# A change to a kernel

A Trainium2 kernel in Tile. Each change is traced through the code before it is run; then its result is given, and at the end why.

## The inputs

From the reference program:

~~~python
D_MODEL = 1024
BATCH = 1
SEQ = 512
DEPTH = 2
DEC_BATCH = 8
DEC_SEQ = 8
PAST_LEN = 4096
PAGE_SIZE = 128
N_AB = (DEPTH + 1) // 2
N_C = DEPTH // 2
RMS_EPS = 1e-6
LN_EPS = 1e-5
RET_HEADS = 4
RET_DK = 128
RET_DV = 128
RET_WIDTH = RET_HEADS * RET_DV
RET_CHUNK = 128
ROPE_BASE = 10000.0
GM_GROUPS = 4
GM_GROUP_DIM = 128
GM_WIDTH = GM_GROUPS * GM_GROUP_DIM
GM_CHUNK = 128
AB_SPLITS = [RET_HEADS * RET_DK, 2 * RET_HEADS * RET_DK, 2 * RET_HEADS * RET_DK + RET_WIDTH,
             2 * RET_HEADS * RET_DK + 2 * RET_WIDTH, 2 * RET_HEADS * RET_DK + 2 * RET_WIDTH + GM_WIDTH]
AB_IN = 2 * RET_HEADS * RET_DK + 2 * RET_WIDTH + 2 * GM_WIDTH
AB_OUT = RET_WIDTH + GM_WIDTH
SWA_HEADS = 16
SWA_KV_HEADS = 2
SWA_HD = 64
SWA_GROUP = SWA_HEADS // SWA_KV_HEADS
WINDOW = 128
SWA_SPLITS = [SWA_HEADS * SWA_HD, (SWA_HEADS + SWA_KV_HEADS) * SWA_HD]
SWA_IN = (SWA_HEADS + 2 * SWA_KV_HEADS) * SWA_HD
SWA_OUT = SWA_HEADS * SWA_HD
D_FF = 4 * D_MODEL
def setup_inputs(seed: int = 0) -> dict:
    key = jax.random.key(seed)
    ks = jax.random.split(key, 24)
    f32 = jnp.float32
    nrm = lambda k, shape, scale: jax.random.normal(k, shape, f32) * scale
    return {
        "x_prompt": nrm(ks[0], (BATCH, SEQ, D_MODEL), 1.0),
        "x_sample": nrm(ks[1], (DEC_BATCH, DEC_SEQ, D_MODEL), 1.0),
        "state_ret": nrm(ks[2], (N_AB, DEC_BATCH, RET_HEADS, RET_DK, RET_DV), 1.0),
        "cache_swa_k": nrm(ks[3], (N_C, DEC_BATCH, WINDOW, SWA_KV_HEADS, SWA_HD), 1.0),
        "cache_swa_v": nrm(ks[4], (N_C, DEC_BATCH, WINDOW, SWA_KV_HEADS, SWA_HD), 1.0),
        "norm_mix": 1.0 + nrm(ks[5], (DEPTH, D_MODEL), 0.05),
        "norm_mlp": 1.0 + nrm(ks[6], (DEPTH, D_MODEL), 0.05),
        "norm_final": 1.0 + nrm(ks[7], (D_MODEL,), 0.05),
        "ab_w_in": nrm(ks[8], (N_AB, D_MODEL, AB_IN), D_MODEL ** -0.5),
        "ab_w_s": nrm(ks[9], (N_AB, GM_GROUPS, GM_CHUNK, GM_CHUNK), GM_CHUNK ** -0.5),
        "ab_b_s": 1.0 + nrm(ks[10], (N_AB, GM_GROUPS, GM_CHUNK), 0.1),
        "ab_ln_g": 1.0 + nrm(ks[11], (N_AB, GM_GROUPS, GM_GROUP_DIM), 0.05),
        "ab_ln_b": nrm(ks[12], (N_AB, GM_GROUPS, GM_GROUP_DIM), 0.05),
        "ab_w_o": nrm(ks[13], (N_AB, AB_OUT, D_MODEL), AB_OUT ** -0.5),
        "swa_w_qkv": nrm(ks[14], (N_C, D_MODEL, SWA_IN), D_MODEL ** -0.5),
        "swa_b_qkv": nrm(ks[15], (N_C, SWA_IN), 0.02),
        "swa_sinks": nrm(ks[16], (N_C, SWA_HEADS), 0.5),
        "swa_w_o": nrm(ks[17], (N_C, SWA_OUT, D_MODEL), SWA_OUT ** -0.5),
        "swa_b_o": nrm(ks[18], (N_C, D_MODEL), 0.02),
        "mlp_w_up": nrm(ks[19], (DEPTH, D_MODEL, D_FF), D_MODEL ** -0.5),
        "mlp_w_down": nrm(ks[20], (DEPTH, D_FF, D_MODEL), D_FF ** -0.5),
    }
def setup_inputs(seed=0):
    import zlib
    import numpy as np
    out = dict(_drawn_inputs(seed))
    spreads = {}
    factors = {'swa_sinks': 8.0, 'swa_b_o': 4.74}
    for name, (base, spread) in spreads.items():
        noise = np.random.default_rng([zlib.crc32(name.encode()), seed]).standard_normal(out[name].shape)
        drawn = base * np.exp(spread * noise) if base else spread * noise
        out[name] = __import__('jax').numpy.asarray(drawn.astype(out[name].dtype))
    for name, factor in factors.items():
        out[name] = (out[name] * factor).astype(out[name].dtype)
    return out
~~~

## The kernel

This version passes the check below. Parts that the changes do not touch are left out, as marked.

~~~python
from contextlib import ExitStack
import numpy as np
import concourse.bacc as bacc
import concourse.bass as bass
import concourse.tile as tile
from concourse import mybir
from concourse.bass_utils import run_bass_kernel_spmd
from concourse._compat import with_exitstack
F32 = mybir.dt.float32
F32R = mybir.dt.float32r
AF = mybir.ActivationFunctionType
ALU = mybir.AluOpType
AX = mybir.AxisListType
PSUM = bass.MemoryType.PSUM
P = 128
D = 1024
KC = D // P
NP = 512
NS = 64
T = NP + NS
TH = T // 2
NB = NP // P
DB = 8
DL = 8
NH = 4
W = 128
FB = 8
PAST = 4096
SCALE_R = 128 ** -0.5
SCALE_S = 64 ** -0.5
RMS_EPS = 1e-6
LN_EPS = 1e-5
MINF = -1e30
NW = 21
NW1 = 26
NSB = 4
NK = 9
NW_ = 6
LATE = 5
LOG_G = np.log1p(-np.exp2(-5.0 - np.arange(NH, dtype=np.float32))).astype(np.float32)
def pow_g(h, e):
    return np.exp(LOG_G[h] * np.asarray(e, np.float32)).astype(np.float32)
def consts0():
    out, where = [], {}
    def put(name, a):
        a = np.asarray(a, np.float32)
        full = np.zeros((P, a.shape[1]), np.float32)
        full[: a.shape[0]] = a
        where[name] = (sum(x.shape[1] for x in out), a.shape[1])
        out.append(full)
    inv = (10000.0 ** (-np.arange(64, dtype=np.float64) / 64)).astype(np.float32)
    pos = np.concatenate([np.arange(NP), np.tile(PAST + np.arange(DL), DB)]).astype(np.float32)
# ... lines 53 to 60 left out
    row = [np.concatenate([pow_g(h, i + 1), np.tile(pow_g(h, np.arange(DL) + 1.0), DB)]) * sc for h in range(NH)]
# ... lines 62 to 66 left out
    same = (t[None, :] // DL == t[:, None] // DL) & (ds >= 0)
# ... lines 68 to 74 left out
def consts1():
# ... lines 76 to 85 left out
    for name, a in (("band", band), ("cache", cache), ("new", new)):
        where[name] = (off, a.shape[1])
        off += a.shape[1]
        parts.append(np.where(a, 0.0, MINF).astype(np.float32))
    return np.concatenate(parts, axis=1), where
C0, C0W, ROT = consts0()
C1, C1W = consts1()
COL = {"mix0": 0, "mlp0": 8, "mix1": 16, "mlp1": 24, "fin": 32, "b_o": 40, "b_qkv": 48, "sink_s": 58}
NCOL = 59
UNIT = ("P1", "P5", "P6", "P2", "P7", "P3", "P4")
SUMS = {"P1": "s1", "P5": "s2", "P2": "s3", "P6": "s4"}
FIRST_UNIT = ("P1", "P2", "P3", "P5", "P6", "P4", "P7")
@with_exitstack
def hybrid_step(ctx: ExitStack, tc: tile.TileContext, a, o):
    nc = tc.nc
    keep = ctx.enter_context(tc.tile_pool(name="keep", bufs=1))
    wp = ctx.enter_context(tc.tile_pool(name="wp", bufs=3))
    ps = ctx.enter_context(tc.tile_pool(name="ps", bufs=2, space=PSUM))
    def halves(ap):
        return ap.rearrange("p (a b) -> p a b", a=2)
    def half(hf):
        return slice(hf * TH, (hf + 1) * TH)
    def acc_tile():
        return ps.tile([P, 2, 512], F32, name="acc", tag="acc", bufs=2)
    def m_tile(name="m"):
        return ps.tile([P, 512], F32, name=name, tag="m", bufs=4)
    def ks(name, dt=F32):
        return keep.tile([P, T], dt, name=name, tag="ks", bufs=NK)
    eps_r = keep.tile([P, 1], F32, name="eps_r")
    nc.gpsimd.memset(eps_r, RMS_EPS)
    gfin = keep.tile([P, KC], F32, name="gfin")
    warm = keep.tile([P, 1], F32, name="warm")
    nc.scalar.activation(out=warm, in_=eps_r, func=AF.Abs_reciprocal_sqrt)
    cols = keep.tile([P, NCOL], F32, name="cols")
    nc.scalar.dma_start(out=cols, in_=a["cols"])
    bq8 = keep.tile([P, KC], F32, name="bq8")
    nc.gpsimd.tensor_scalar(out=bq8, in0=cols[:, COL["b_qkv"]:COL["b_qkv"] + KC], scalar1=SCALE_S, scalar2=None,
                            op0=ALU.mult)
    nc.gpsimd.tensor_scalar(out=gfin, in0=cols[:, COL["fin"]:COL["fin"] + KC], scalar1=-0.5, scalar2=None,
                            op0=ALU.mult)
    h, first = [], []
    for c in range(KC):
        t = keep.tile([P, T], F32, name=f"h{c}")
        nc.sync.dma_start(out=t, in_=a["xT"][c])
        h.append(t)
        if c % 2 == 0:
            raw = wp.tile([P, 512], F32, name="rawf", tag="raw", bufs=3)
            nc.sync.dma_start(out=raw, in_=a["w_first"][c // 2])
            first.append(raw)
    idle = ks("idle")
    nc.vector.memset(idle, 0.0)
    cold = m_tile("cold")
    for _ in range(9):
        nc.tensor.matmul(cold[:, 0:P], lhsT=idle[:, 0:P], rhs=idle[:, 0:P], start=True, stop=True)
    ident = keep.tile([P, P], F32, name="ident")
# ... lines 141 to 143 left out
    ones_d = keep.tile([P, P], F32, name="ones_d")
    nc.gpsimd.memset(ones_d, 1.0 / D)
    ones_dr = keep.tile([P, P], F32R, name="ones_dr")
    nc.gpsimd.tensor_copy(out=ones_dr, in_=ones_d)
    w_in, w_qkv = a["w_in"], a["w_qkv"]
    Q, K, V, G, U, GV = ([w_in[4 * j + i] for i in range(4)] for j in range(6))
    order = [V[1], Q[0], K[1], Q[1], V[2], K[2], Q[2], V[3], K[3], Q[3], *GV, *G, *U]
    jobs = [(("left", "right")[j], i) for i in range(len(order)) for j in range(2)]
    spare = []
    def add_pieces(aps):
        for ap in aps:
            jobs.extend([("left", len(order)), ("right", len(order))])
            order.append(ap)
    def add_unit(pair, first):
        jobs.extend((n, len(order)) for n in (FIRST_UNIT if first else UNIT))
        order.extend(pair)
    def add_units(w):
        for m in range(KC // 2):
            add_unit([w[m, i] for i in range(2)], m == 0)
            if m % 2:
                spare.append(len(order) - 1)
    def mlp_order(l, last):
        up, dn = a[f"w_up{l}"], a[f"w_dn{l}"]
        for r in range(32 // FB):
            add_pieces([up[r * FB + f] for f in range(FB)])
            for m in range(KC // 2):
                if last and r == 32 // FB - 1 and m == KC // 2 - 1:
                    add_pieces([dn[r, m, i] for i in range(2)])
                    continue
                add_unit([dn[r, m, i] for i in range(2)], m == 0)
                if m % 2:
                    spare.append(len(order) - 1)
    add_units(a["w_o0"])
    mlp_order(0, False)
    add_pieces([w_qkv[j] for j in (8, 9, 0, 1, 2, 3, 4, 5, 6, 7)])
    add_pieces([a["w_o1"][c] for c in range(KC)])
    mlp_order(1, True)
    raws, parts, owed, spare_open = [], [], [], [False]
    used, done, summed = [0], [0], [0]
    sums, sum_pool = {}, [None]
    def split_into(src, hi, lo, eng=None):
        nc.scalar.copy(out=hi, in_=src)
        (eng or nc.vector).tensor_tensor(out=lo, in0=src, in1=hi.bitcast(F32), op=ALU.subtract)
    def load_to(n):
        while len(raws) < min(n, len(order)):
            if len(raws) in spare:
                raw = sum_pool[0].tile([P, 1024], F32, name="raw", tag="q", bufs=1)
            else:
                raw = wp.tile([P, 1024], F32, name="raw", tag="raw", bufs=3)
            nc.sync.dma_start(out=raw, in_=order[len(raws)].rearrange("p k c -> p (k c)"))
            raws.append(raw)
    def load_free():
        while len(raws) < len(order):
            n = len(raws)
            if n in spare:
                free = spare_open[0] and all(i < done[0] for i in spare if i < n)
            else:
                same = [i for i in range(n) if i not in spare]
                free = len(same) < 3 or same[-3] < done[0]
            if not free:
                break
            load_to(n + 1)
    def blocks_of(i):
        load_to(i + 2)
        return {"a11": raws[i][:, 0:512], "a12": raws[i][:, 512:1024],
                "a21": raws[i + 1][:, 0:512], "a22": raws[i + 1][:, 512:1024]}
    def total(k, i):
        if (k, i) not in sums:
            b = blocks_of(i)
            x, y = {"s1": ("a21", "a22"), "s2": ("s1", "a11"), "s3": ("a21", "a11"), "s4": ("s2", "a12")}[k]
            x = b[x] if x in b else total(x, i)
            sums[k, i] = sum_pool[0].tile([P, 512], F32, name=k, tag="sum", bufs=4)
            nc.vector.tensor_tensor(out=sums[k, i], in0=x, in1=b[y], op=ALU.add)
        return sums[k, i]
    SOURCE = {"P1": "a11", "P2": "a12", "P4": "a22", "P5": "s1", "P6": "s2", "P7": "s3", "P3": "s4"}
    def prepare():
        n, i = jobs[len(parts)]
        if n in ("left", "right"):
            load_to(i + 1)
            src = raws[i][:, 0:512] if n == "left" else raws[i][:, 512:1024]
        else:
            src = blocks_of(i).get(SOURCE[n])
            src = total(SOURCE[n], i) if src is None else src
        hi, lo = (wp.tile([P, 512], F32R, name=t, tag=t, bufs=NW_) for t in ("whi", "wlo"))
        nc.scalar.copy(out=hi, in_=src)
        owed.append((src, hi, lo, n, i))
        parts.append((hi, lo))
    def split_high(n):
        while len(parts) < min(n, len(jobs)):
            prepare()
    def split_low(n=1):
        for _ in range(min(n, len(owed))):
            src, hi, lo, n_, i = owed.pop(0)
            nc.vector.tensor_tensor(out=lo, in0=src, in1=hi.bitcast(F32), op=ALU.subtract)
            if n_ == "P2":
                total("s4", i)
                total("s3", i)
            if n_ in ("right", "P2", "P4"):
                done[0] = i + (2 if n_ == "P4" else 1)
    def split_to(n):
        while len(parts) < min(n, len(jobs)):
            prepare()
            split_low(len(owed))
    def ahead_to(n):
        n = min(n, len(jobs))
        while len(parts) < n or owed:
            while summed[0] < min(len(parts) + 2, len(jobs)):
                job, i = jobs[summed[0]]
                k = SUMS.get(job)
                if k:
                    total(k, i)
                summed[0] += 1
            if len(parts) < n:
                prepare()
            split_low()
        load_free()
    def take(n):
        i = used[0]
        used[0] += n
        split_to(i + n)
        return parts[i:i + n]
    def pieces(n, ahead=1):
        i = used[0]
        split_to(i + 2 * n + 2 * ahead)
        load_to(done[0] + 2)
        return take(2 * n)
    def block(outs, w, x, sides, start, stop):
        for si, (w_, x_) in enumerate(((w[0], x[0]), (w[0], x[1]), (w[1], x[0]))):
            for hf, out in zip(sides, outs):
                nc.tensor.matmul(out, lhsT=w_, rhs=x_[:, hf if isinstance(hf, slice) else half(hf)],
                                 start=(start and si == 0), stop=(stop and si == 2))
    def product(out, w, x, ks_, start, stop, by_block=False):
        pairs = ((0, 0), (0, 1), (1, 0))
        if by_block:
            steps = [(k, s) for k in ks_ for s in ((0, 0), (1, 0), (0, 1))]
        else:
            steps = [(k, s) for s in pairs for k in ks_]
        for n, (k, (wi, xi)) in enumerate(steps):
            nc.tensor.matmul(out, lhsT=w[wi][:, k * P:(k + 1) * P], rhs=x(k)[xi], start=(start and n == 0),
                             stop=(stop and n == len(steps) - 1), skip_group_check=True)
    def cut(piece, k):
        return [w[:, (k % 4) * P:(k % 4 + 1) * P] for w in piece[k // 4]]
    def gemm(xs, outs=None, sides=(0, 1), mid=None, ahead=1):
        n = len(xs)
        view = None
        if outs is None:
            acc = acc_tile()
            outs, view = [acc[:, hf, 0:TH] for hf in range(2)], acc[:, :, 0:TH]
        got = pieces(n // 8, ahead)
        for k in range(n):
            for fn in (mid or {}).get(k, ()):
                fn()
            block(outs, cut(got, k), xs[k], sides, k == 0, k == n - 1)
        return view
    slot = [0]
    due = {}
    def later(d, fn):
        due.setdefault(slot[0] + d, []).append(fn)
    def stages():
        for fn in due.pop(slot[0], []):
            fn()
        slot[0] += 1
    def drain():
        while due:
            stages()
    def chunk(xs, evac):
        evac(gemm(xs))
        stages()
    def newton(x, r0, out):
        nc.vector.tensor_tensor(out=x, in0=x, in1=r0, op=ALU.mult)
        nc.vector.tensor_scalar(out=x, in0=x, scalar1=-0.5, scalar2=1.5, op0=ALU.mult, op1=ALU.add)
        nc.vector.tensor_tensor(out=out, in0=x, in1=r0, op=ALU.mult)
    def two_parts(sq, temp):
        hi, lo = temp("sqh", F32R), temp("sql", F32R)
        split_into(sq, hi, lo)
        return hi, lo
    def mean_rsqrt(ones_r, sq, out, temp, parts_=None):
        hi, lo = parts_ or two_parts(sq, temp)
        r0, x = temp("rs0"), temp("rsx")
        for hf in range(2):
            ms = m_tile("ms")
            nc.tensor.matmul(ms[:, 0:TH], lhsT=ones_r, rhs=hi[:, half(hf)], start=True, stop=False)
            nc.tensor.matmul(ms[:, 0:TH], lhsT=ones_r, rhs=lo[:, half(hf)], start=False, stop=True)
            nc.scalar.activation(out=r0[:, half(hf)], in_=ms[:, 0:TH], func=AF.Abs_reciprocal_sqrt, bias=eps_r)
            nc.vector.scalar_tensor_tensor(out=x[:, half(hf)], in0=ms[:, 0:TH], scalar=RMS_EPS, in1=r0[:, half(hf)],
                                           op0=ALU.add, op1=ALU.mult)
        newton(x, r0, out)
    class Norm:
        def __init__(self, gcol):
            self.gcol, self.xs, self.ssq = gcol, [], None
        def chunk(self, c, eng=None):
            self.operands(c)
            self.square(c, eng=eng)
        def operands(self, c):
            g = cols[:, self.gcol + c:self.gcol + c + 1]
            hi = keep.tile([P, T], F32R, name="xhi", tag="xhi", bufs=KC)
            lo = keep.tile([P, T], F32R, name="xlo", tag="xlo", bufs=KC)
            nc.scalar.activation(out=hi, in_=h[c], func=AF.Copy, scale=g)
            nc.vector.scalar_tensor_tensor(out=lo, in0=h[c], scalar=g, in1=hi.bitcast(F32),
                                           op0=ALU.mult, op1=ALU.subtract)
            self.xs.append((hi, lo))
        def square(self, c, pool=False, add=True, eng=None):
            sq = ks("ssq" if c == 0 else "sq")
            if pool:
                nc.gpsimd.tensor_tensor(out=sq, in0=h[c], in1=h[c], op=ALU.mult)
            else:
                nc.scalar.activation(out=sq, in_=h[c], func=AF.Square)
            if not add:
                return sq
            if c == 0:
                self.ssq = sq
            else:
                (eng or nc.gpsimd).tensor_tensor(out=self.ssq, in0=self.ssq, in1=sq, op=ALU.add)
        def finish(self, parts_=None):
            self.rstd = ks("rstd")
            mean_rsqrt(ones_dr, self.ssq, self.rstd, ks, parts_)
            self.rv = halves(self.rstd)
    def add_residual(dc, view, bias=None):
        hv = halves(h[dc])
        if bias is None:
            nc.vector.tensor_tensor(out=hv, in0=view, in1=hv, op=ALU.add)
        else:
            nc.vector.scalar_tensor_tensor(out=hv, in0=view, scalar=bias, in1=hv, op0=ALU.add, op1=ALU.add)
    def mlp(norm, nxt):
        with tc.tile_pool(name="mlp", bufs=2) as mp:
            sum_pool[0] = mp
            with tc.manual_schedule(engines={mybir.EngineType.DVE, mybir.EngineType.Activation}):
                left = rounds_of(norm, nxt, mp)
            if nxt is None:
                last_unit(*left)
    class Closing(Norm):
        def operands(self, c):
            pass
    def rounds_of(norm, nxt, mp):
        rounds, closing = 32 // FB, Closing(COL["fin"])
        def up():
            acc, got = acc_tile(), take(2)
            for k in range(KC):
                block([acc[:, hf, 0:TH] for hf in range(2)], cut(got, k), norm.xs[k], (0, 1), k == 0, k == KC - 1)
            ahead_to(used[0] + NW_ - 2)
            return acc[:, :, 0:TH]
        def flat(v):
            return v.rearrange("p a b -> p (a b)")
        for r in range(rounds):
            acts, firsts = [], []
            for p in range(FB // 2):
                q = mp.tile([P, 8, TH], F32, name="q", tag="q", bufs=1)
                hi = mp.tile([P, 7, TH], F32R, name="ahi", tag="ahi", bufs=FB // 2)
                lo = mp.tile([P, 7, TH], F32R, name="alo", tag="alo", bufs=FB // 2)
                for j in range(2):
                    view = up()
                    if r == 0 and p == 0 and j == 0:
                        norm.finish()
                    t = mp.tile([P, T], F32, name="t", tag="t")
                    nc.vector.scalar_tensor_tensor(out=halves(t), in0=view, scalar=0.0, in1=norm.rv,
                                                   op0=ALU.max, op1=ALU.mult)
                    if p == FB // 2 - 1 and j == 1:
                        ahead_to(used[0] + NW_ - 1)
                    seg = slice(2 * j, 2 * j + 2)
                    nc.scalar.activation(out=flat(q[:, seg]), in_=t, func=AF.Square)
                def two(s0, s1):
                    nc.scalar.copy(out=hi[:, s0 - 1:s1 - 1], in_=q[:, s0:s1])
                    nc.vector.tensor_tensor(out=lo[:, s0 - 1:s1 - 1], in0=q[:, s0:s1],
                                            in1=hi.bitcast(F32)[:, s0 - 1:s1 - 1], op=ALU.subtract)
                b12 = q[:, 0]
                combine(*(q[:, i] for i in range(8)))
                two(1, 4)
                two(4, 8)
                acts.append([[t_[:, i] for i in range(7)] for t_ in (hi, lo)])
                if nxt is None and r == rounds - 1:
                    bh, bl = (mp.tile([P, TH], F32R, name=n, tag=n, bufs=FB // 2) for n in ("b12h", "b12l"))
                    split_into(b12, bh, bl)
                    firsts.append((bh, bl))
            between = []
            spare_open[0] = True
            for m in range(KC // 2):
                if r == rounds - 1 and m == KC // 2 - 1 and nxt is None:
                    break
                down_unit(acts, m, m == 0, between, nxt or closing)
                between = [2 * m, 2 * m + 1] if r == rounds - 1 else []
            spare_open[0] = False
        if nxt is None:
            for c in between:
                closing.chunk(c, nc.vector)
        return acts, firsts, closing
    def combine(b12, b11, b22, b21, t1, t2, t3, t4):
        nc.vector.tensor_tensor(out=t1, in0=b11, in1=b12, op=ALU.subtract)
        nc.vector.scalar_tensor_tensor(out=t2, in0=t1, scalar=-1.0, in1=b22, op0=ALU.mult, op1=ALU.subtract)
        nc.vector.tensor_tensor(out=t3, in0=b22, in1=b12, op=ALU.subtract)
        nc.vector.scalar_tensor_tensor(out=t4, in0=t2, scalar=-1.0, in1=b21, op0=ALU.mult, op1=ALU.subtract)
    def down_unit(acts, m, first, between, nxt, fresh=False):
        operand = {"P1": 0, "P2": 2, "P3": 1, "P5": 3, "P6": 4, "P7": 5, "P4": 6}
        row1, row2 = h[2 * m], h[2 * m + 1]
        both = acc_tile()
        x, v = both[:, 0, 0:TH], both[:, 1, 0:TH]
        n2, n1 = slice(0, TH), slice(TH, T)
        def bank(name):
            return m_tile(name)[:, 0:TH]
        def run(n, out, start, stop=True, ks_=range(4), w=None, ahead=NW_ - 1):
            w = w or take(1)[0]
            product(out, w, lambda k: [t[operand[n]] for t in acts[k]], ks_, start, stop, m == KC // 2 - 1)
            if ahead:
                ahead_to(used[0] + ahead)
        def to_h(row, cols_, src, op):
            nc.vector.tensor_tensor(out=row[:, cols_], in0=row[:, cols_], in1=src, op=op)
        def shared(src):
            to_h(row1, n2, src, ALU.add)
            to_h(row2, n2, src, ALU.subtract)
# ... lines 452 to 482 left out
        nc.scalar.copy(out=y, in_=x)
# ... lines 484 to 490 left out
        nc.scalar.copy(out=z, in_=x)
# ... lines 492 to 496 left out
        w_ = bank("w")
        nc.scalar.copy(out=w_, in_=z)
# ... lines 499 to 516 left out
    def output_units(acts, nxt):
        between, spare_open[0] = [], True
        for m in range(KC // 2):
            down_unit(acts, m, m == 0, between, nxt, m == 0)
            between = [2 * m, 2 * m + 1]
        spare_open[0] = False
    def last_unit(acts, firsts, closing):
# ... lines 524 to 526 left out
        def factor(side, last):
            ms = m_tile("msf")[:, 0:TH]
            nc.tensor.matmul(ms, lhsT=ones_d, rhs=ssq[:, side], start=True, stop=False)
            nc.tensor.matmul(ms, lhsT=ones_d, rhs=last, start=False, stop=True)
            r0, x, r = (ks(n)[:, 0:TH] for n in ("rs0", "rsx", "rsf"))
            nc.scalar.activation(out=r0, in_=ms, func=AF.Abs_reciprocal_sqrt, bias=eps_r)
            nc.vector.scalar_tensor_tensor(out=x, in0=ms, scalar=RMS_EPS, in1=r0, op0=ALU.add, op1=ALU.mult)
            nc.vector.tensor_tensor(out=x, in0=x, in1=r0, op=ALU.mult)
            nc.vector.scalar_tensor_tensor(out=r, in0=x, scalar=-3.0, in1=r0, op0=ALU.add, op1=ALU.mult)
            return r
        def write(side, r, chunks):
            for c in chunks:
                src = h[c][:, side]
                dst = ys[c - c0][:, side] if c >= c0 else src
                nc.vector.scalar_tensor_tensor(out=dst, in0=src, scalar=gfin[:, c:c + 1], in1=r,
                                               op0=ALU.mult, op1=ALU.mult)
                queue = nc.scalar if side.start and c % 2 else nc.sync
                queue.dma_start(out=o["y"][:, c, side], in_=dst)
        def sums(hf, j, ssq):
            side = half(hf)
            hv = h[c0 + j][:, side]
            nc.vector.tensor_tensor(out=hv, in0=dn[hf, j], in1=hv, op=ALU.add)
            sq = ks("sqf")[:, 0:TH]
            nc.scalar.activation(out=sq, in_=hv, func=AF.Square)
            if j == 0:
                nc.gpsimd.tensor_tensor(out=ssq[:, side], in0=ssq[:, side], in1=sq, op=ALU.add)
            return sq
        dn, r0 = {}, None
        for hf in range(2):
# ... lines 556 to 568 left out
    def mixer0(norm, nxt):
        with tc.tile_pool(name="mx0", bufs=2) as wide, ExitStack() as early:
            mp = early.enter_context(tc.tile_pool(name="mx0e", bufs=2))
            def w(name, dt=F32):
                return wide.tile([P, T], dt, name=name, tag="w", bufs=NW)
            def con(name):
                off, wd = C0W[name]
                return cst[:, off:off + wd]
            accs = [acc_tile() for _ in range(2)]
            rest = []
            for c in range(KC):
# ... lines 580 to 582 left out
                if c % 2 == 0:
                    hi = wp.tile([P, 512], F32R, name="whf", tag="whi", bufs=NW_)
                    lo = wp.tile([P, 512], F32R, name="wlf", tag="wlo", bufs=NW_)
# ... lines 586 to 604 left out
            cst = mp.tile([P, C0.shape[1]], F32, name="cst", bufs=1)
# ... lines 606 to 615 left out
            ones_v = mp.tile([P, P], F32R, name="ones_v", bufs=1)
            nc.gpsimd.tensor_scalar(out=ones_v, in0=ones_d, scalar1=float(D // P), scalar2=None, op0=ALU.mult)
            eps_l = mp.tile([P, 1], F32, name="eps_l", bufs=1)
# ... lines 619 to 636 left out
            def rest_of(first, rest, src, make):
                hi, lo = make("ohi", F32R), make("olo", F32R)
                split_into(src, hi, lo)
                for i in range(2):
                    first.append(halves(hi)[:, i])
                    rest.append(halves(lo)[:, i])
            def rotary(view, out):
                t1, t2 = w("t1"), w("t2")
                nc.vector.tensor_tensor(out=halves(t1), in0=view, in1=halves(cosr), op=ALU.mult)
                nc.vector.tensor_tensor(out=halves(t2[0:64]), in0=view[64:128], in1=halves(sinr[64:128]), op=ALU.mult)
                nc.vector.tensor_tensor(out=halves(t2[64:128]), in0=view[0:64], in1=halves(sinr[0:64]), op=ALU.mult)
                nc.gpsimd.tensor_tensor(out=out, in0=t1, in1=t2, op=ALU.add)
            def to_tokens(src):
                tp, tq = m_tile("tp"), m_tile("tq")
                for n in range(NB):
                    nc.tensor.transpose(out=tp[:, n * P:(n + 1) * P], in_=src[:, n * P:(n + 1) * P], identity=ident)
                nc.tensor.transpose(out=tq[0:NS, 0:P], in_=src[:, NP:T], identity=ident)
                return tp, tq
            vts, kts, kTs, qTs, s0s, ons = {}, {}, {}, {}, {}, {}
            def v_out(hd, view):
# ... lines 657 to 663 left out
                def tokens():
# ... lines 665 to 667 left out
                    vs = mp.tile([NS, P], F32, name="vs", tag="vs")
                    nc.scalar.copy(out=vs, in_=tq[0:NS, 0:P])
                    vms = []
                    v2 = [mp.tile([P, P], F32R, name=n_, tag=n_) for n_ in ("v2h", "v2l")]
# ... lines 672 to 676 left out
                    for i in range(2):
                        vm = mp.tile([P, DB, P], F32R, name=f"vm{i}", bufs=1)
# ... lines 679 to 683 left out
            def k_out(hd, view):
                kT = kTs[hd] = w("kT")
                rotary(view, kT)
                def tokens():
                    tp, tq = to_tokens(kT)
                    kt = w("kt")[:, 0:NP].rearrange("p (n c) -> p n c", n=NB)
                    nc.scalar.activation(out=kt, in_=tp, func=AF.Copy, scale=con("kdec")[:, hd:hd + 1])
                    ks_ = mp.tile([NS, P], F32, name="ks_", tag="ks_")
                    nc.scalar.activation(out=ks_, in_=tq[0:NS, 0:P], func=AF.Copy,
                                         scale=con("kdecs")[0:NS, hd:hd + 1])
                    k2 = mp.tile([P, P], F32R, name="k2", tag="k2")
                    nc.scalar.copy(out=k2[0:NS], in_=ks_)
                    nc.vector.tensor_tensor(out=k2[NS:P], in0=ks_, in1=k2.bitcast(F32)[0:NS], op=ALU.subtract)
                    kts[hd] = kt, k2
                later(1, tokens)
            def q_out(hd, view):
                s0 = s0s[hd] = mp.tile([P, DB, P], F32, name="s0", tag="s0")
                nc.sync.dma_start(out=s0, in_=a["s0"][hd])
                qT = qTs[hd] = w("qT")
                rotary(view, qT)
                qd = w("qd")
                dec = con("qdec")[:, hd * (P + NS):(hd + 1) * (P + NS)]
                nc.gpsimd.tensor_tensor(out=qd[:, 0:NP].rearrange("p (n i) -> p n i", n=NB),
                                        in0=qT[:, 0:NP].rearrange("p (n i) -> p n i", n=NB),
                                        in1=dec[:, None, 0:P].broadcast_to([P, NB, P]), op=ALU.mult)
                nc.gpsimd.tensor_tensor(out=qd[:, NP:T], in0=qT[:, NP:T], in1=dec[:, P:P + NS], op=ALU.mult)
                later(1, lambda: scores(hd, qd))
            def scores(hd, qd):
# ... lines 712 to 729 left out
                cxs = mp.tile([P, 2, P], F32, name="cxs", tag="cxs")
# ... lines 731 to 735 left out
                sds = mp.tile([NS, NS], F32, name="sds", tag="sds")
# ... lines 737 to 744 left out
                later(1, lambda: mix(hd, qd, sd, sds, st, cxs))
            def mix(hd, qd, sd, sds, st, cxs):
                s0 = s0s[hd]
                (vt, vs, vms), (kt, k2) = vts[hd], kts[hd]
                g8 = float(pow_g(hd, DL))
                oT = w("oT")
                op_ = m_tile("op")
                for n in range(NB):
                    s_ = slice(n * P, (n + 1) * P)
                    nc.tensor.matmul(op_[:, s_], lhsT=vt[:, n, :], rhs=sd[:, n, :], start=True, stop=(n == 0))
                    if n > 0:
                        nc.tensor.matmul(op_[:, s_], lhsT=st[:, n - 1, :], rhs=qd[:, s_], start=False, stop=True)
                os_ = m_tile("os")
                nc.tensor.matmul(os_[:, 0:NS], lhsT=vs, rhs=sds, start=True, stop=False)
                for grp in range(2):
                    nc.tensor.matmul(os_[:, 32 * grp:32 * (grp + 1)], lhsT=cxs[:, grp, :], rhs=con("sel"),
                                     start=False, stop=(grp == 1))
                nc.scalar.copy(out=oT[:, 0:NP], in_=op_)
                nc.scalar.copy(out=oT[:, NP:T], in_=os_[:, 0:NS])
                for hf in range(2):
                    bs = slice(hf * 4, (hf + 1) * 4)
                    kvs = m_tile("kvs")
                    for i in range(2):
                        nc.tensor.matmul(kvs, lhsT=k2, rhs=vms[i][:, bs, :], start=(i == 0), stop=(i == 1))
                    nc.vector.scalar_tensor_tensor(out=s0[:, bs, :].rearrange("p b v -> p (b v)"),
                                                   in0=s0[:, bs, :].rearrange("p b v -> p (b v)"),
                                                   scalar=g8, in1=kvs, op0=ALU.mult, op1=ALU.add)
                nc.sync.dma_start(out=o["ret_s"][:, hd].rearrange("b d v -> d b v"), in_=s0)
                osq = w("osq")
                nc.scalar.activation(out=osq, in_=oT, func=AF.Square)
                osq_parts = two_parts(osq, w)
                def normalise():
                    ro = w("ro")
                    mean_rsqrt(ones_v, osq, ro, w, osq_parts)
                    nc.gpsimd.tensor_tensor(out=oT, in0=oT, in1=ro, op=ALU.mult)
                    ons[hd] = oT
                later(1, normalise)
            def gate_out(hd, view):
                gz = w("gz")
                nc.vector.tensor_tensor(out=halves(gz), in0=view, in1=rv, op=ALU.mult)
                nc.scalar.activation(out=gz, in_=gz, func=AF.Silu)
                nc.vector.tensor_tensor(out=gz, in0=gz, in1=ons[hd], op=ALU.mult)
                keep_out(hd, gz)
            oms = {}
            def gv_out(g, view):
                gz = w("gvz")
                nc.vector.tensor_tensor(out=halves(gz), in0=view, in1=rv, op=ALU.mult)
                nc.scalar.activation(out=gz, in_=gz, func=AF.Gelu)
                later(1, lambda: layernorm(g, gz))
            def layernorm(g, gz):
                tp, tq = to_tokens(gz)
                blocks = [(P, tp[:, n * P:(n + 1) * P]) for n in range(NB)] + [(NS, tq[0:NS, 0:P])]
                mv = mp.tile([P, NB + 1, 2], F32, name="mv", tag="mv")
                nc.gpsimd.memset(mv, 1.0)
                for n, (rows_, src) in enumerate(blocks):
                    bst = mp.tile([P, 6], F32, name="bst", tag="bst", bufs=4)
# ... lines 801 to 803 left out
                r0, x, rl = (mp.tile([P, NB + 1], F32, name=n_, tag=n_) for n_ in ("rl0", "rlx", "rl"))
# ... lines 805 to 807 left out
                gvn = mp.tile([P, NB + 1, P], F32, name="gvn", tag="gvn", bufs=3)
# ... lines 809 to 835 left out
            def u_out(g, view):
                gu = w("gu")
                nc.vector.tensor_tensor(out=halves(gu), in0=view, in1=rv, op=ALU.mult)
                nc.scalar.activation(out=gu, in_=gu, func=AF.Gelu)
                nc.vector.tensor_tensor(out=gu, in0=gu, in1=oms[g], op=ALU.mult)
                keep_out(4 + g, gu)
# ... lines 842 to 852 left out
            for hd in (2, 3):
                if hd == 3:
                    rows = mp.tile([P, 3 * 512], F32, name="rows", bufs=1)
# ... lines 856 to 860 left out
            for g in range(4):
                chunk(xs, lambda v: gv_out(g, v))
                if g == 0:
                    wst = mp.tile([P, NH, P], F32, name="wst", bufs=1)
                    nc.sync.dma_start(out=wst, in_=a["wst"])
                    ws8 = mp.tile([NS, NH, NS], F32, name="ws8", bufs=1)
# ... lines 867 to 875 left out
            end = early.enter_context(tc.tile_pool(name="mx0l", bufs=2))
            sum_pool[0] = end
            late[0] = lambda name, dt: end.tile([P, T], dt, name=name, tag="late", bufs=14)
# ... lines 879 to 885 left out
    def mixer1(norm, nxt):
        with tc.tile_pool(name="mx1", bufs=2) as mp:
            def w(name, dt=F32):
                return mp.tile([P, T], dt, name=name, tag="w", bufs=NW1)
            def con(name):
                off, wd = C1W[name]
                return cst[:, off:off + wd]
            cst = mp.tile([P, C1.shape[1]], F32, name="cst1", bufs=1)
            nc.sync.dma_start(out=cst, in_=a["c1"])
            sinks = mp.tile([P, 16], F32, name="sinks", bufs=1)
# ... lines 896 to 900 left out
            rows_of = [slice(0, 64), slice(64, 128)]
            def scaled(view):
                z = w("z")
                if isinstance(view, list):
                    for hf in range(2):
                        nc.vector.tensor_tensor(out=z[:, half(hf)], in0=view[hf], in1=norm.rv[:, hf], op=ALU.mult)
                else:
                    nc.vector.tensor_tensor(out=halves(z), in0=view, in1=norm.rv, op=ALU.mult)
                return z
# ... lines 910 to 912 left out
            def keys():
                norm.finish()
                nc.vector.tensor_tensor(out=halves(kT), in0=kview, in1=norm.rv, op=ALU.mult)
                nc.scalar.activation(out=kT, in_=kT, func=AF.Identity, bias=bq[:, 8:9])
            def stacked():
                for kv, kr in enumerate(rows_of):
                    for ds_ in rows_of:
                        nc.scalar.copy(out=kst[kv][0][ds_], in_=kT[kr, 0:NP])
                    own = kst[kv][0].bitcast(F32)
                    for ds_ in rows_of:
                        nc.gpsimd.tensor_tensor(out=kst[kv][1][ds_], in0=kT[kr, 0:NP], in1=own[kr], op=ALU.subtract)
            vt = w("vt")[:, 0:NP].rearrange("p (n c) -> p n c", n=NB)
            kvs = mp.tile([NS, 2, P], F32, name="kvs", bufs=1)
            vs = kvs[:, 0, :]
            def v_out(view):
                vT = scaled(view)
                nc.scalar.activation(out=vT, in_=vT, func=AF.Identity, bias=bq[:, 9:10])
                def tokens():
# ... lines 931 to 938 left out
                    klast = mp.tile([P, P], F32, name="klast", bufs=1)
# ... lines 940 to 951 left out
            qs = mp.tile([P, DB, KC, DL], F32, name="qs", bufs=1)
            outs = [None] * KC
            ss, pts = {}, {}
            def get_out(c):
                if outs[c] is None:
                    if c < LATE:
                        outs[c] = w("ohi", F32R), w("olo", F32R)
                    else:
                        outs[c] = tuple(keep.tile([P, T], F32R, name="o" + t, tag=t, bufs=KC) for t in ("xhi", "xlo"))
                return outs[c]
            def softmax(s, m, cuts, sink, tag, eng):
                cnt = len(cuts)
                nm = mp.tile([P, cnt], F32, name="nmax", tag=tag + "n", bufs=4)
                nc.vector.tensor_scalar(out=nm, in0=m, scalar1=-1.0, scalar2=None, op0=ALU.mult)
                den = mp.tile([P, cnt], F32, name="den", tag=tag + "d", bufs=3)
# ... lines 967 to 969 left out
                es = mp.tile([P, cnt], F32, name="es", tag=tag + "e", bufs=3)
# ... lines 971 to 981 left out
            def q_out(c, view):
                z = scaled(view)
                nc.scalar.activation(out=qs[:, :, c, :], in_=z[:, NP:T].rearrange("p (b l) -> p b l", b=DB),
                                     func=AF.Identity, bias=bq8[:, c:c + 1], scale=SCALE_S)
                qf = z[:, 0:NP]
                nc.scalar.activation(out=qf, in_=qf, func=AF.Identity, bias=bq8[:, c:c + 1], scale=SCALE_S)
                q = [w(f"q{kv}", F32R)[:, 0:NP] for kv in range(2)]
                for kv in range(2):
                    rs, other = rows_of[kv], rows_of[1 - kv]
                    nc.scalar.copy(out=q[kv][rs], in_=qf[rs])
                    nc.gpsimd.tensor_tensor(out=q[kv][other], in0=qf[rs], in1=q[kv].bitcast(F32)[rs], op=ALU.subtract)
                return q
            def scores(c, q, kv, np_):
                hd = kv * 8 + c
                sink = sinks[:, hd:hd + 1]
                if np_ == 0:
                    ss[c, kv] = (mp.tile([P, NB, 2 * P], F32, name="s", tag="s", bufs=NSB),
                                 mp.tile([P, NB], F32, name="smax", tag="smm", bufs=4))
# ... lines 1000 to 1017 left out
            def transpose_p(c, kv, np_):
                s = ss[c, kv][0]
                if np_ == 0:
                    pts[c, kv] = mp.tile([P, NB, 2, P], F32, name="pT", tag="pT", bufs=3)
# ... lines 1022 to 1048 left out
            def each(fn, *args):
                return [lambda x=x: fn(*args, *x) for x in heads]
            samp = {}
            def sample_scores():
# ... lines 1053 to 1065 left out
                for hf in range(2):
                    s = mp.tile([P, 4, W + NS], F32, name="sS", tag="s", bufs=NSB)
                    m = mp.tile([P, 4], F32, name="smaxS", tag="smm", bufs=4)
# ... lines 1069 to 1077 left out
            def sample_transpose():
                samp["pT"] = []
                for hf in range(2):
                    s = samp["s"][hf]
                    pT = mp.tile([P, 4, 2, P], F32, name="pTS", tag="pT", bufs=3)
# ... lines 1083 to 1133 left out
            got = [pieces(1) for _ in range(2)]
            def part(j, hf, ks_):
                for k in ks_:
                    block([accs[j][:, hf, 0:TH]], cut(got[j], k), outs[k], [hf], k == 0, k == KC - 1)
            def run(fns):
                for fn in fns:
                    fn()
# ... lines 1141 to 1159 left out
            part(0, 1, range(0, 7))
            part(0, 0, [7])
            part(1, 0, [7])
            part(0, 1, [7])
            for dc in range(KC):
                if dc == 1:
                    part(1, 1, range(KC))
                if dc < 2:
                    view = accs[dc][:, :, 0:TH]
                else:
                    view = gemm(outs)
                add_residual(dc, view, cols[:, COL["b_o"] + dc:COL["b_o"] + dc + 1])
                nxt.chunk(dc)
    n_mix0, n_mlp0, n_mix1, n_mlp1 = (Norm(COL[n]) for n in ("mix0", "mlp0", "mix1", "mlp1"))
# ... lines 1174 to 1177 left out
OUTS = {
# ... lines 1179 to 1187 left out
def layouts(i):
    def chunks(w):
        r, c = w.shape
        return w.reshape(r // P, P, c // P, P).transpose(2, 1, 0, 3)
    def down(w):
        r = len(w) // D
        return w.reshape(r, 4, 2, P, 4, 2, P).transpose(0, 4, 5, 3, 2, 1, 6).reshape(r, 4, 2, P, 8, P)
    def cols(v):
        return v.reshape(-1, P).T
    x = np.concatenate([i["x_prompt"][0], i["x_sample"].reshape(NS, D)])
    wq = i["swa_w_qkv"][0]
    wq = np.concatenate([wq[:, :D].reshape(D, 2, 8, 64).transpose(0, 2, 1, 3).reshape(D, D), wq[:, D:]], axis=1)
    bq = i["swa_b_qkv"][0]
    bq = np.concatenate([bq[:D].reshape(2, 8, 64).transpose(1, 0, 2).reshape(D), bq[D:]])
    wo1 = i["swa_w_o"][0].reshape(2, 8, 64, D).transpose(1, 0, 2, 3).reshape(D, D)
    ws = i["ab_w_s"][0]
    sinks = i["swa_sinks"][0]
    w_in = chunks(i["ab_w_in"][0])
    out = {
        "w_first": np.stack([w_in[8], w_in[4]], axis=2).reshape(P, 4, 512).transpose(1, 0, 2),
        "xT": x.T.reshape(KC, P, T),
        "cols": np.concatenate([cols(i["norm_mix"][0]), cols(i["norm_mlp"][0]), cols(i["norm_mix"][1]),
                                cols(i["norm_mlp"][1]), cols(i["norm_final"]), cols(i["swa_b_o"][0]), cols(bq),
                                np.repeat(sinks, DL)[:, None]], axis=1),
        "rows": np.concatenate([i["ab_ln_g"][0].reshape(-1), i["ab_ln_b"][0].reshape(-1), i["ab_b_s"][0].reshape(-1)]),
        "sinks": sinks,
        "w_in": w_in,
        "w_o0": down(i["ab_w_o"][0])[0],
        "wst": ws.transpose(2, 0, 1),
        "ws8": np.tile(ws[:, :DL, :DL].transpose(2, 0, 1), (DB, 1, DB)),
        "s0": i["state_ret"][0].transpose(1, 2, 0, 3),
        "w_qkv": chunks(wq),
        "w_o1": chunks(wo1),
        "ckT": i["cache_swa_k"][0].transpose(2, 3, 0, 1).reshape(P, DB, W),
        "cache_k": i["cache_swa_k"][0].reshape(DB, W, P),
        "cache_v": i["cache_swa_v"][0].reshape(DB, W, P),
        "c0": C0,
        "c1": C1,
        "rot": ROT,
    }
    for l in range(2):
        out[f"w_up{l}"] = chunks(i["mlp_w_up"][l])
        out[f"w_dn{l}"] = down(i["mlp_w_down"][l])
    return {k: np.ascontiguousarray(v) for k, v in out.items()}
def kernel(**inputs):
    arrays = layouts({k: np.asarray(v) for k, v in inputs.items()})
    nc = bacc.Bacc("TRN2", target_bir_lowering=False, num_devices=1)
    a = {k: nc.dram_tensor("in_" + k, v.shape, F32, kind="ExternalInput").ap() for k, v in arrays.items()}
    o = {k: nc.dram_tensor("out_" + k, s, F32, kind="ExternalOutput").ap() for k, s in OUTS.items()}
    with tile.TileContext(nc) as tc:
        hybrid_step(tc, a, o)
    r = run_bass_kernel_spmd(nc, [{"in_" + k: v for k, v in arrays.items()}], core_ids=[0]).results[0]
    y = r["out_y"].transpose(2, 1, 0).reshape(T, D)
    return (
        np.ascontiguousarray(y[:NP]).reshape(1, NP, D),
        np.ascontiguousarray(y[NP:]).reshape(DB, DL, D),
        r["out_ret_p"].reshape(1, 1, NH, P, P),
        r["out_ret_s"].reshape(1, DB, NH, P, P),
        r["out_gm"].reshape(1, DB, DL, 512),
        r["out_ck_p"].reshape(1, 1, W, 2, 64),
        r["out_cv_p"].reshape(1, 1, W, 2, 64),
        r["out_ck_s"].reshape(1, DB, W, 2, 64),
        r["out_cv_s"].reshape(1, DB, W, 2, 64),
    )
~~~

## The check

Each version is built for the chip and then run in the instruction-level simulator with its race detector on. The run must end, and the outputs must be finite and agree with the reference within bounds. A version can fail by a data race, a semaphore race, a deadlock, NaN or inf, wrong values, a read of memory that it has not written, or a refusal by the build. The simulator fills memory that was never written with NaN and refuses most reads of bytes that still belong to an earlier tile. Tile gives a tile its slot at its first write; tiles of one tag take their slots in the order in which the code first writes them, while other ready work may be reordered; a deadlock over slots is found when the kernel is built.

## Change 1, to the kernel above

~~~diff
--- before.py
+++ after.py
@@ -94,6 +94,7 @@
 NCOL = 59
 UNIT = ("P1", "P5", "P6", "P2", "P7", "P3", "P4")
 SUMS = {"P1": "s1", "P5": "s2", "P2": "s3", "P6": "s4"}
+MIX = ((1, 0), (1, 1), (2, 0), (3, 0))
 FIRST_UNIT = ("P1", "P2", "P3", "P5", "P6", "P4", "P7")
 @with_exitstack
 def hybrid_step(ctx: ExitStack, tc: tile.TileContext, a, o):
@@ -157,6 +158,8 @@
     def add_unit(pair, first):
         jobs.extend((n, len(order)) for n in (FIRST_UNIT if first else UNIT))
         order.extend(pair)
+    def in_units(r, p):
+        return r > 0 and p % 2 == 1
     def add_units(w):
         for m in range(KC // 2):
             add_unit([w[m, i] for i in range(2)], m == 0)
@@ -165,7 +168,12 @@
     def mlp_order(l, last):
         up, dn = a[f"w_up{l}"], a[f"w_dn{l}"]
         for r in range(32 // FB):
-            add_pieces([up[r * FB + f] for f in range(FB)])
+            for p in range(FB // 2):
+                pair = [up[r * FB // 2 + p, i] for i in range(2)]
+                if in_units(r, p):
+                    add_unit(pair, False)
+                else:
+                    add_pieces(pair)
             for m in range(KC // 2):
                 if last and r == 32 // FB - 1 and m == KC // 2 - 1:
                     add_pieces([dn[r, m, i] for i in range(2)])
@@ -376,12 +384,71 @@
             pass
     def rounds_of(norm, nxt, mp):
         rounds, closing = 32 // FB, Closing(COL["fin"])
+        operand = {"P1": 0, "P2": 2, "P3": 1, "P5": 3, "P6": 4, "P7": 5, "P4": 6}
+        mixed = []
         def up():
             acc, got = acc_tile(), take(2)
-            for k in range(KC):
-                block([acc[:, hf, 0:TH] for hf in range(2)], cut(got, k), norm.xs[k], (0, 1), k == 0, k == KC - 1)
+            for n, k in enumerate((0, 1, 2, 4, 5, 6, 3, 7)):
+                block([acc[:, hf, 0:TH] for hf in range(2)], cut(got, k), norm.xs[2 * (k % 4) + k // 4], (0, 1),
+                      n == 0, n == KC - 1)
             ahead_to(used[0] + NW_ - 2)
             return acc[:, :, 0:TH]
+        def mix(i):
+            a, b = 2 * i, 2 * i + 1
+            ga, gb = (cols[:, norm.gcol + c:norm.gcol + c + 1] for c in (a, b))
+            one, two_ = slice(TH, T), slice(0, TH)
+            t1, t3, u2, u4 = (mp.tile([P, TH], F32, name=n, tag="sum", bufs=4) for n in ("x1", "x3", "x2", "x4"))
+            nc.scalar.activation(out=t3, in_=h[a][:, two_], func=AF.Copy, scale=ga)
+            for out, src, g, in1, op in ((t1, h[a][:, one], ga, t3, ALU.subtract), (t3, h[b][:, two_], gb, t3, ALU.subtract),
+                                         (u2, h[b][:, two_], gb, t1, ALU.add), (u4, h[b][:, one], gb, u2, ALU.subtract)):
+                nc.vector.scalar_tensor_tensor(out=out, in0=src, scalar=g, in1=in1, op0=ALU.mult, op1=op)
+            place = [ks("xn") for _ in range(4)] if i % 2 else [mp.tile([P, T], F32, name="xn", tag="xn", bufs=8)
+                                                                        for _ in range(4)]
+            place = [halves(t.bitcast(F32R))[:, j] for t in place for j in range(2)]
+            his, los = place[0:4], place[4:8]
+            for src, sign, hi, lo in zip((t1, u2, t3, u4), (1, -1, 1, -1), his, los):
+                nc.scalar.activation(out=hi, in_=src, func=AF.Copy, scale=float(sign))
+                nc.vector.scalar_tensor_tensor(out=lo, in0=src, scalar=float(sign), in1=hi.bitcast(F32),
+                                               op0=ALU.mult, op1=ALU.subtract)
+            parts_ = []
+            for part, mine in zip(range(2), (his, los)):
+                xa, xb = norm.xs[a][part], norm.xs[b][part]
+                parts_.append([xa[:, one], xb[:, two_], xb[:, one]] + mine)
+            mixed.append(parts_)
+        def up_unit(q):
+            both = acc_tile()
+            x, f = both[:, 0, 0:TH], both[:, 1, 0:TH]
+            def run(n, out, start, ahead=NW_ - 1):
+                product(out, take(1)[0], lambda k: [t[operand[n]] for t in mixed[k]], range(4), start, True, True)
+                if ahead:
+                    ahead_to(used[0] + ahead)
+            def copied(name, src):
+                out = m_tile(name)[:, 0:TH]
+                nc.scalar.copy(out=out, in_=src)
+                ahead_to(used[0] + NW_ - 1)
+                return out
+            def scaled(seg, src, op):
+                nc.vector.scalar_tensor_tensor(out=q[:, seg], in0=src, scalar=0.0, in1=norm.rv[:, seg % 2],
+                                               op0=op, op1=ALU.mult)
+            run("P1", x, True, 0)
+            y = copied("y", x)
+            run("P5", f, True)
+            run("P6", x, False, 0)
+            z = copied("z", x)
+            nc.scalar.copy(out=q[:, 3], in_=f)
+            run("P2", y, False)
+            scaled(1, y, ALU.max)
+            run("P7", z, False, 0)
+            w_ = copied("w", z)
+            nc.vector.tensor_tensor(out=q[:, 2], in0=z, in1=q[:, 3], op=ALU.add)
+            scaled(2, q[:, 2], ALU.min)
+            run("P3", x, False)
+            nc.vector.tensor_tensor(out=q[:, 0], in0=x, in1=q[:, 3], op=ALU.add)
+            scaled(0, q[:, 0], ALU.max)
+            nc.scalar.activation(out=flat(q[:, 0:2]), in_=flat(q[:, 0:2]), func=AF.Square)
+            run("P4", w_, False)
+            scaled(3, w_, ALU.min)
+            nc.scalar.activation(out=flat(q[:, 2:4]), in_=flat(q[:, 2:4]), func=AF.Square)
         def flat(v):
             return v.rearrange("p a b -> p (a b)")
         for r in range(rounds):
@@ -390,17 +457,20 @@
                 q = mp.tile([P, 8, TH], F32, name="q", tag="q", bufs=1)
                 hi = mp.tile([P, 7, TH], F32R, name="ahi", tag="ahi", bufs=FB // 2)
                 lo = mp.tile([P, 7, TH], F32R, name="alo", tag="alo", bufs=FB // 2)
-                for j in range(2):
+                if in_units(r, p):
+                    up_unit(q)
+                for j in range(0 if in_units(r, p) else 2):
                     view = up()
                     if r == 0 and p == 0 and j == 0:
                         norm.finish()
-                    t = mp.tile([P, T], F32, name="t", tag="t")
-                    nc.vector.scalar_tensor_tensor(out=halves(t), in0=view, scalar=0.0, in1=norm.rv,
+                    seg = slice(2 * j, 2 * j + 2)
+                    nc.vector.scalar_tensor_tensor(out=q[:, seg], in0=view, scalar=0.0, in1=norm.rv,
                                                    op0=ALU.max, op1=ALU.mult)
                     if p == FB // 2 - 1 and j == 1:
                         ahead_to(used[0] + NW_ - 1)
-                    seg = slice(2 * j, 2 * j + 2)
-                    nc.scalar.activation(out=flat(q[:, seg]), in_=t, func=AF.Square)
+                    nc.scalar.activation(out=flat(q[:, seg]), in_=flat(q[:, seg]), func=AF.Square)
+                    if r == 0 and (p, j) in MIX:
+                        mix(MIX.index((p, j)))
                 def two(s0, s1):
                     nc.scalar.copy(out=hi[:, s0 - 1:s1 - 1], in_=q[:, s0:s1])
                     nc.vector.tensor_tensor(out=lo[:, s0 - 1:s1 - 1], in0=q[:, s0:s1],
@@ -1192,6 +1262,8 @@
     def down(w):
         r = len(w) // D
         return w.reshape(r, 4, 2, P, 4, 2, P).transpose(0, 4, 5, 3, 2, 1, 6).reshape(r, 4, 2, P, 8, P)
+    def up(w):
+        return w.reshape(4, 2, P, 16, 2, P).transpose(3, 4, 2, 1, 0, 5).reshape(16, 2, P, 8, P)
     def cols(v):
         return v.reshape(-1, P).T
     x = np.concatenate([i["x_prompt"][0], i["x_sample"].reshape(NS, D)])
@@ -1226,12 +1298,12 @@
         "rot": ROT,
     }
     for l in range(2):
-        out[f"w_up{l}"] = chunks(i["mlp_w_up"][l])
+        out[f"w_up{l}"] = up(i["mlp_w_up"][l])
         out[f"w_dn{l}"] = down(i["mlp_w_down"][l])
     return {k: np.ascontiguousarray(v) for k, v in out.items()}
 def kernel(**inputs):
     arrays = layouts({k: np.asarray(v) for k, v in inputs.items()})
-    nc = bacc.Bacc("TRN2", target_bir_lowering=False, num_devices=1)
+    nc = bacc.Bacc("TRN2", target_bir_lowering=False, num_devices=1, dynamic_dma_scratch_size=4096)
     a = {k: nc.dram_tensor("in_" + k, v.shape, F32, kind="ExternalInput").ap() for k, v in arrays.items()}
     o = {k: nc.dram_tensor("out_" + k, s, F32, kind="ExternalOutput").ap() for k, s in OUTS.items()}
     with tile.TileContext(nc) as tc:
~~~

### Trace

1. The diff, hunk by hunk.
   - `MIX` lists four (p, j) points in round 0.
   - `in_units(r, p)` is true for r = 1..3 and p = 1 or 3.
   - `mlp_order` queues up-weights in pairs; the chosen pairs go through `add_unit(pair, False)` (order `UNIT`).
   - `rounds_of` gains `operand` and `mixed`. `up()` walks k as 0,1,2,4,5,6,3,7 with operand `norm.xs[2 * (k % 4) + k // 4]`.
   - `mix(i)` takes four tiles of tag "sum" (`bufs=4`, pool `mp`) and four [P, T] tiles, from "ks" or from the new tag "xn" (`bufs=8`).
   - `up_unit(q)` takes one acc tile and three "m" banks and writes q[:, 0:4].
   - The tile `t` goes; its product is written into q directly.
   - The host adds layout `up`, and the builder call sets `dynamic_dma_scratch_size=4096`.

2. Host layout against `up()`. The reshape is `(4, 2, P, 16, 2, P)` and the transpose `(3, 4, 2, 1, 0, 5)`, so a piece is [p][s][k][c] with input chunk 2k+s. For column block k = 5, k % 4 = 1 and k // 4 = 1, which gives chunk 3: `norm.xs[3]`. k = 0 gives chunk 0 and k = 7 chunk 7. start falls on n = 0 and stop on n = 7. The row pair f = 2m+i matches `up[r * FB // 2 + p, i]`. These agree.

3. Algebra of the unit. Column 1 is TH:T and column 2 is 0:TH. `mix` puts b12 in t3, then t1 = b11 − b12, t3 = b22 − b12, u2 = b22 + t1 and u4 = b21 − u2. `combine` has t2 = −t1 − b22 = −u2 and t4 = −t2 − b21 = −u4. The signs (1, −1, 1, −1) supply exactly that, and the list b11, b22, b21, t1, t2, t3, t4 matches `operand`.
   With s1 = a21+a22, s2 = s1+a11, s3 = a21+a11 and s4 = s2+a12:
   - p1+p2 = c11, scaled into q1.
   - p1+p6+p5+p3 = c12, into q0.
   - p1+p6+p7+p5 = −c22, into q2.
   - p1+p6+p7+p4 = −c21, into q3.
   
   The negated rows use `ALU.min`, and the square removes the sign. q3 holds p5 until both `in1=q[:, 3]` reads are done. The values are right.

4. PSUM accumulation onto copied data. `copied` writes an m bank from ScalarE, and a matmul with start False adds to it. The Trainium skill's PSUM page says that ScalarE writes do not change the written-bits, so the bits must already be set over columns 0:TH. The first `up_unit` follows round 0's four `down_unit` calls, whose visible lines also copy into y, z and w banks and rotate the four m slots. Parts of `down_unit` are left out, so the exact bank sequence cannot be walked; nothing printed shows a clear bit.

5. SBUF room. The "xn" tag adds 8 × 2304 = 18432 bytes, `t` removes 2 × 2304 = 4608, and scratch falls from 16384 to 4096.
   - keep: h 18432, xhi/xlo 36864, ks 20736, three 512-byte matrices 1536, small tiles about 384: 77952.
   - wp: raw 12288 plus whi/wlo 24576 = 36864.
   - mlp: q 9216, ahi/alo 64512, sum 8192, b12h/b12l 9216, xn 18432 = 109568.
   
   The total is about 224384 against 229376 − 4096 = 225280. Lines 141 to 143 are unseen, but the visible tiles fit.

6. The "ks" slots. `mix(1)` and `mix(3)` take eight, and `norm.rstd` is the ninth. Is anything else from ks needed while they are held? `finish` runs at r = 0, p = 0, before them. The next "ssq"/"sq" come from chunks handed in `between`, non-empty only after m = 0 of the last round, when every `up_unit` has already been issued. So those waits point backwards. No cycle there.

7. The "sum" slots. `total` writes `sum_pool[0].tile([P, 512], F32, name=k, tag="sum", bufs=4)`, with `sum_pool[0] = mp`. `mix` writes its x1, x3, x2, x4 under that tag in that pool. Can all four slots hold live sums when a `mix` runs?
   Count jobs from the start of the MLP: round 0's eight pieces are jobs 0 to 15 (left and right). Then comes unit m = 0 in `FIRST_UNIT` order: 16 = P1, 17 = P2, 18 = P3, 19 = P5, 20 = P6, 21 = P4, 22 = P7.
   - (1,0), third `up()`: used = 6, `ahead_to(10)`; looks at jobs below 12. No sums.
   - (1,1): used = 8, ahead 12. No sums.
   - (2,0): used = 10, ahead 14; looks below 16. No sums.
   - (3,0): used = 14, `ahead_to(18)`. Jobs 16 and 17 are prepared.

8. Inside that `ahead_to(18)`. With len(parts) = 16, the scan `summed[0] < min(len(parts) + 2, len(jobs))` reaches jobs 16 and 17: `SUMS` gives s1 for P1 and s3 for P2. Job 17 is then prepared, and its `split_low` reaches
   `if n_ == "P2": total("s4", i)`,
   which needs s2, which uses s1. So s1, s3, s2 and s4 are all written: four tiles, four slots. The loop runs `while len(parts) < n or owed`, so P2's low half is certainly split before it returns.

9. Who still reads them? s4 feeds P3, s1 feeds P5, s2 feeds P6 and s3 feeds P7 (`SOURCE`). Those are jobs 18, 19, 20 and 22, whose `nc.scalar.copy(out=hi, in_=src)` and low subtraction are issued by later `prepare` and `split_low` calls. The earliest is in the next `up()` (j = 1), with used = 16 and `ahead_to(20)`.
   Between the two, the code issues the scale on VectorE, the square on ScalarE, and `mix(MIX.index((3, 0)))` = `mix(3)`. Its first writing instruction is
   `nc.scalar.activation(out=t3, in_=h[a][:, two_], func=AF.Copy, scale=ga)`,
   the fifth "sum" tile. It needs one of the four slots released.

10. Can ScalarE run the later copies first? The loop body is inside `tc.manual_schedule(engines={mybir.EngineType.DVE, mybir.EngineType.Activation})`, which names both engines of these reads; read as keeping the written order, the copies of P3, P5, P6 and P7 stand behind t3's write on ScalarE. The Trainium skill's PSUM page also says the ScalarE queue is strict FIFO, so once placed they cannot pass. t3 waits for a sum's release, and the release waits for a copy behind t3. The earlier sum tiles of `mix(0)` to `mix(2)` do not help: their slots are the ones s1 to s4 took over.

11. Could a sum already be dead? s3 is read only by P7, s4 only by P3; s1's use in s2 and s2's use in s4 are done, but P5 and P6 remain. All four are live.

12. Remaining places. In rounds 1 to 3 no `mix` runs, so "sum" holds only unit sums. In `up_unit` each engine operand is legal: VectorE takes one PSUM input with an SBUF one, and ScalarE copies PSUM to PSUM in fp32.

13. Weighing: the algebra, layout and space close; the PSUM bits rest partly on unseen lines. The sum-slot cycle in `mix(3)` of the first MLP follows from printed lines. It is met when slots are assigned, before any value exists. The remaining doubt is how strictly `manual_schedule` keeps order. The forecast is a deadlock over the "sum" slots, found in the build.

Verdict before the run: it deadlocks (chance of passing: 9 in 100).

### Result

The version deadlocked.

~~~text
DeadlockException: Deadlock detected!
Tile raw_3875 (needed by I-3876, InstDMACopy from kernel.py::201) is waiting for a slot of tag 'q' of pool 'mlp' (bufs=1); all of that tag's slots are held by q_3656.
Tile x3_3725 (needed by I-3728, InstActivation from kernel.py::401) is waiting for a slot of tag 'sum' of pool 'mlp' (bufs=4); all of that tag's slots are held by s1_3638, s2_3718, s3_3708, s4_3720.
Tile raw_3879 (needed by I-3880, InstDMACopy from kernel.py::201) is waiting for a slot of tag 'raw' (without tag= or offset=, a tile's tag is its name) of pool 'wp' (bufs=3); all of that tag's slots are held by raw_3560, raw_3644, raw_3877.
If the tiles on a line above must be live at the same time, raise bufs= for their tag or give some of them another tag.
  line 1309, in kernel: with tile.TileContext(nc) as tc:
~~~

## Trying a fix

Steps 7 to 10 found this: x3_3725 is the t3 of mix(3), and s1_3638, s2_3718, s3_3708 and s4_3720 hold all four "sum" slots. The q and raw lines follow from it. The mixes need points before s1 is written at (2,1).

~~~diff
--- before.py
+++ after.py
@@ -95,5 +95,5 @@
 UNIT = ("P1", "P5", "P6", "P2", "P7", "P3", "P4")
 SUMS = {"P1": "s1", "P5": "s2", "P2": "s3", "P6": "s4"}
-MIX = ((1, 0), (1, 1), (2, 0), (3, 0))
+MIX = ((0, 1), (1, 0), (1, 1), (2, 0))
 FIRST_UNIT = ("P1", "P2", "P3", "P5", "P6", "P4", "P7")
 @with_exitstack
~~~

At (2,0), used is 10 and ahead_to(14) scans no job past 15, so the last mix precedes s1. mix(0) now follows norm.finish, and mix(1) needs four "ks" slots beside rstd, which fit. SBUF totals do not change; a separate tag of 4608 bytes would exceed step 5's room. The main remaining risk is a later fault in the up units, such as a PSUM bit or a slot wait, that this deadlock hid; passing is likely. Chance of passing: 83 in 100.

The patched version passed the check.

The code now writes the last mix before s1. The build met no slot deadlock, so the waits on "q" and "raw" went with it. The patch cures the fault for the check, though it was not run on a chip. Nothing of the change is given up: all four mixes stay, the first three one `up()` call earlier and the last two calls earlier, so their "xn" and "ks" tiles are held longer. No second place needs mending. The space total still rests on step 5, with lines 141 to 143 unseen.

## Why change 1 failed

The deciding rule is that tiles of one tag share its `bufs` slots, and under a kept written order a new tile's first write cannot wait for a reader that stands behind it on the same engine, or that depends on work that does. The tag and the count come from the code, the wait from the message. Before the change only `total` wrote "sum", and the reads of older sums were written before their slots came round again.

On a chip. The build stops while the instructions are being ordered, so no program exists and nothing reaches a chip.

The trace in hindsight. The verdict was right, by the true cause. Steps 7 to 9 decided it, with step 10 supplying the written order.

Step 7 is off: "looks below 16" at (2,0) should be below 15, since the last scan runs with 13 parts; "looks at jobs below 12" at (1,0) should be below 11. Step 8 places s1 too late: the scan "reaches jobs 16 and 17" holds only for 17, because s1 came in (2,1), at 15 parts. The message agrees, numbering s1_3638 before q_3656 and the other sums after it. Neither slip changes the four live sums.

Step 10's reading of `tc.manual_schedule` was an assumption that the result supports. Step 4 rested on left-out lines of `down_unit` and stays unproved by printed lines, though the patched version passed with the unit unchanged.

To carry over. When new temporaries share a tag with look-ahead sums under a kept engine order, count the live tiles at each insertion point, including those that a prefetch call makes early, and check that enough slots are freed by readers that neither stand behind the new tiles' first writes on a kept engine nor depend on work that does.
